# A change to a kernel

A Trainium2 kernel in Tile. Each change is traced through the code before it is run; then its result is given, and at the end why.

## The inputs

From the reference program:

~~~python
D_MODEL = 1024
BATCH = 1
SEQ = 512
DEPTH = 1
PLE_DIM = 256
D_FF = 4 * D_MODEL
EPS = 1e-6
RET_HEADS = 4
RET_DK = 128
RET_DV = 256
RET_CHUNK = 128
RET_QK = RET_HEADS * RET_DK
RET_V = RET_HEADS * RET_DV
ATT_PATTERNS = ((128, 1), (512, 4), (2048, 16))
N_GROUPS = len(ATT_PATTERNS)
ATT_HEADS = 4
ATT_HD = 128
ATT_W = ATT_HEADS * ATT_HD
ROPE_THETA = 10000.0
N_BRANCH = 2
IN_SIZES = (RET_QK, RET_QK, RET_V, RET_V,
            N_GROUPS * ATT_W, N_GROUPS * ATT_W, N_GROUPS * ATT_W,
            N_BRANCH * D_MODEL)
D_IN = int(sum(IN_SIZES))
IN_OFFSETS = tuple(int(o) for o in np.cumsum(IN_SIZES)[:-1])
kernel_name = "hybrid_gated_retention_dilated_attn_block"
_drawn_inputs = setup_inputs
def setup_inputs(seed: int = 0) -> dict:
    key = jax.random.key(seed)
    ks = jax.random.split(key, 20)
    f32 = jnp.float32
    def nrm(k, shape, scale):
        return jax.random.normal(k, shape, f32) * scale
    def gain(k, shape):
        return 1.0 + 0.02 * jax.random.normal(k, shape, f32)
    return {
        "x": nrm(ks[0], (BATCH, SEQ, D_MODEL), 1.0),
        "p": nrm(ks[1], (DEPTH, BATCH, SEQ, PLE_DIM), 1.0),
        "w_in": nrm(ks[2], (DEPTH, D_MODEL, D_IN), D_MODEL ** -0.5),
        "b_gate": nrm(ks[3], (DEPTH, N_BRANCH * D_MODEL), 0.01),
        "g_mix": gain(ks[4], (DEPTH, D_MODEL)),
        "q_gain": gain(ks[5], (DEPTH, N_GROUPS, ATT_HD)),
        "k_gain": gain(ks[6], (DEPTH, N_GROUPS, ATT_HD)),
        "ret_gn": gain(ks[7], (DEPTH, RET_V)),
        "w_ret_out": nrm(ks[8], (DEPTH, RET_V, D_MODEL), RET_V ** -0.5),
        "w_att_out": nrm(ks[9], (DEPTH, ATT_W, D_MODEL), ATT_W ** -0.5),
        "w_o": nrm(ks[10], (DEPTH, D_MODEL, D_MODEL), D_MODEL ** -0.5),
        "g_mlp": gain(ks[11], (DEPTH, D_MODEL)),
        "w_up": nrm(ks[12], (DEPTH, D_MODEL, D_FF), D_MODEL ** -0.5),
        "w_down": nrm(ks[13], (DEPTH, D_FF, D_MODEL), D_FF ** -0.5),
        "g_ple": gain(ks[14], (DEPTH, D_MODEL)),
        "w_ple_proj": nrm(ks[15], (DEPTH, PLE_DIM, D_MODEL), PLE_DIM ** -0.5),
        "w_ple_gate": nrm(ks[16], (DEPTH, D_MODEL, D_MODEL), D_MODEL ** -0.5),
    }
def setup_inputs(seed=0):
    import zlib
    import numpy as np
    out = dict(_drawn_inputs(seed))
    spreads = {}
    factors = {'b_gate': 28.29,
     'g_mix': 4.202,
     'q_gain': 39.781,
     'k_gain': 39.525,
     'ret_gn': 21.755,
     'g_mlp': 12.223,
     'g_ple': 200.0,
     'p': 8.0,
     'w_ple_proj': 8.0,
     'w_ple_gate': 8.0}
    for name, (base, spread) in spreads.items():
        noise = np.random.default_rng([zlib.crc32(name.encode()), seed]).standard_normal(out[name].shape)
        drawn = base * np.exp(spread * noise) if base else spread * noise
        out[name] = __import__('jax').numpy.asarray(drawn.astype(out[name].dtype))
    for name, factor in factors.items():
        out[name] = (out[name] * factor).astype(out[name].dtype)
    return out
~~~

## The kernel

This version passes the check below.

~~~python
from contextlib import ExitStack
import numpy as np
import concourse.bacc as bacc
import concourse.bass as bass
import concourse.tile as tile
from concourse import mybir
from concourse.bass_utils import run_bass_kernel_spmd
from concourse.masks import make_identity
F32 = mybir.dt.float32
F32R = mybir.dt.float32r
AF = mybir.ActivationFunctionType
ALU = mybir.AluOpType
AX = mybir.AxisListType
P = 128
S = 512
D = 1024
NT = S // P
KD = D // P
DFF = 4 * D
NF = DFF // 512
H = 4
HD = 128
NG = 3
DIL = 4
EPS = 1e-6
SCALE = HD ** -0.5
NEG = -3.0e38
WARM = 12
RQ, RK, RV, RG = 0, 512, 1024, 2048
AQ, AK, AV = 3072, 4608, 6144
GR, GA = 7680, 8704
def shape_constants():
    f = np.float32
    pos = np.arange(S, dtype=f)
    lin = np.arange(64, dtype=f) * f(1 / 63)
    ret = (1 / (10000.0 ** lin.astype(np.float64)).astype(f)).astype(f)
    rope = np.power(10000.0, (-np.arange(0, HD, 2, dtype=f) / f(HD)).astype(np.float64)).astype(f)
    cst = np.zeros((2, S, 2, HD), f)
    for n, fr in enumerate((rope, ret)):
        ang = (pos[:, None] * fr[None]).astype(np.float64)
        c, s = np.cos(ang).astype(f), np.sin(ang).astype(f)
        cst[n, :, 0] = np.concatenate([c, c], 1)
        cst[n, :, 1] = np.concatenate([-s, s], 1)
    i, j = np.arange(P)[:, None], np.arange(P)[None]
    mask = np.full((P, 4 * P), NEG, f)
    mask[:, 0:P][j >= i] = 0.0
    mask[:, P : 2 * P][j <= i] = 0.0
    mask[:, 2 * P : 3 * P][j <= i] = 0.0
    mask[:, 3 * P :][(j <= i) & ((i - j) % 4 == 0)] = 0.0
    log_g = np.log1p(-np.exp2(-5.0 - np.arange(H, dtype=np.float64)))
    d = np.arange(S)[None] - np.arange(P)[:, None]
    dec = np.exp(log_g[:, None, None] * np.maximum(d, 0)[None]) * (HD ** -0.5)
    dec = np.where(d[None] >= 0, dec, 0.0).astype(f)
    return {"c_rot": cst.reshape(2 * S, 2 * HD), "c_mask": mask, "c_dec": dec}
def R(ap):
    return ap.bitcast(F32R)
class Block:
    def __init__(self, ctx, tc, a):
        self.tc, self.nc, self.a = tc, tc.nc, a
        pool = lambda n, b, **k: ctx.enter_context(tc.tile_pool(name=n, bufs=b, **k))
        self.const = pool("const", 1)
        self.wraw = pool("wraw", 3)
        self.wsp = pool("wsp", 4)
        self.bigp = pool("bigp", 16)
        self.tmpp = pool("tmpp", 12)
        self.tabp = pool("tabp", 4)
        self.sm = pool("sm", 8)
        self.psg = pool("psg", 4, space=bass.MemoryType.PSUM)
        self.psa = pool("psa", 4, space=bass.MemoryType.PSUM)
        self.dram = pool("dram", 1, space=bass.MemoryType.DRAM)
        self.n = 0
        self.ev = 0
        self.clock = 0
        self.queue = []
        self.done = set()
        self.plan, self.raws, self.loaded, self.used = [], [], [], 0
    def later(self, lag, fn, key=None):
        self.queue.append((self.clock + lag, fn, key))
    def pop(self, i):
        _, fn, key = self.queue.pop(i)
        fn()
        if key is not None:
            self.done.add(key)
    def tick(self):
        self.clock += 1
        for i, (ready, _, _) in enumerate(self.queue):
            if ready <= self.clock:
                self.pop(i)
                return
    def force(self, key):
        while key not in self.done:
            self.pop(0)
    def nm(self, s):
        self.n += 1
        return f"{s}{self.n}"
    def big(self, s="b"):
        return self.bigp.tile([P, 4, 512], F32, tag="big", name=self.nm(s))
    def tmp(self, s="t"):
        return self.tmpp.tile([P, 512], F32, tag="tmp", name=self.nm(s))
    def small(self, w, s="s"):
        return self.sm.tile([P, w], F32, tag=f"sm{w}", name=self.nm(s))
    def bank(self, s="pa"):
        return self.psa.tile([P, 512], F32, tag="psa", name=self.nm(s))
    def gbank(self, s="pg"):
        return self.psg.tile([P, 512], F32, tag="psg", name=self.nm(s))
    def evac(self, out, in_):
        self.ev ^= 1
        if self.ev:
            self.nc.scalar.activation(out, in_, AF.Copy)
        else:
            self.nc.vector.tensor_copy(out, in_)
    AHEAD = 2
    def plan_rows(self, w, c0, nk, r0=0):
        for u in range(nk // 2):
            self.plan.append((w[r0 + 256 * u : r0 + 256 * (u + 1), c0 : c0 + 512], 2 * u if w is self.w_in else None))
    def plan_cols(self, w, c0, nk):
        for u in range(nk // 4):
            self.plan.append((w[512 * u : 512 * (u + 1), c0 : c0 + 256], 4 * u if w is self.w_in else None))
    def fetch(self, n):
        while len(self.raws) < min(len(self.plan), n):
            src, g0 = self.plan[len(self.raws)]
            raw = self.wraw.tile([P, 1024], F32, tag="raw", name=self.nm("raw"))
            k = src.shape[0] // P
            raw = raw.rearrange("p (k n) -> p k n", k=k)
            self.nc.sync.dma_start(raw, src.rearrange("(k p) n -> p k n", p=P))
            self.raws.append((raw, g0))
    def ahead(self, n):
        while len(self.loaded) < min(len(self.plan), self.used + n):
            self.fetch(len(self.loaded) + 1)
            self.loaded.append(self.split_unit(*self.raws[len(self.loaded)]))
    def units(self, n):
        self.ahead(n + (self.AHEAD if self.used else 0))
        out = self.loaded[self.used : self.used + n]
        self.used += n
        return out
    def split_unit(self, raw, g0):
        nc = self.nc
        k = raw.shape[1]
        hi = self.wsp.tile([P, 1024], F32, tag="whi", name=self.nm("whi")).rearrange("p (k n) -> p k n", k=k)
        lo = self.wsp.tile([P, 1024], F32, tag="wlo", name=self.nm("wlo")).rearrange("p (k n) -> p k n", k=k)
        if g0 is None:
            nc.scalar.activation(R(hi), raw, AF.Copy)
            nc.vector.tensor_tensor(R(lo), raw, hi, op=ALU.subtract)
        else:
            for i in range(k):
                g = self.gcol[:, g0 + i : g0 + i + 1]
                nc.scalar.activation(R(hi[:, i]), raw[:, i], AF.Copy, scale=g)
                nc.vector.scalar_tensor_tensor(R(lo[:, i]), raw[:, i], g, hi[:, i], op0=ALU.mult, op1=ALU.subtract)
        return R(hi), R(lo)
    def mm3(self, ps, sh, sl, mh, ml, first, last):
        t = self.nc.tensor
        t.matmul(ps, sh, mh, start=first, stop=False)
        t.matmul(ps, sh, ml, start=False, stop=False)
        t.matmul(ps, sl, mh, start=False, stop=last)
    def rows_gemm(self, act, nk, consume, perm=False, group=2, need=None, wave=False):
        banks = [None] * NT
        nu = nk // 2
        if wave:
            us = []
            for t, u in sorted(((t, u) for t in range(NT) for u in range(nu)), key=lambda p: (max(p), p)):
                if u == len(us):
                    us += self.units(1)
                need(t)
                if u == 0:
                    banks[t] = self.gbank()
                wh, wl = us[u]
                for k in range(2):
                    kk = 2 * u + k
                    sh, sl = self.stat(act, kk, t, perm)
                    self.mm3(banks[t], sh, sl, wh[:, k], wl[:, k], kk == 0, kk == nk - 1)
                if u == nu - 1:
                    consume(t, banks[t])
            return
        for u0 in range(0, nu, group):
            us = self.units(min(group, nu - u0))
            for t in range(NT):
                if need is not None:
                    need(t)
                if u0 == 0:
                    banks[t] = self.gbank()
                for u, (wh, wl) in enumerate(us):
                    for k in range(2):
                        kk = 2 * (u0 + u) + k
                        sh, sl = self.stat(act, kk, t, perm)
                        self.mm3(banks[t], sh, sl, wh[:, k], wl[:, k], kk == 0, kk == nk - 1)
                    if u0 + u < nu - 1:
                        self.tick()
                if u0 + len(us) == nu:
                    consume(t, banks[t])
                    self.tick()
    def stat(self, act, k, t, perm):
        out = []
        for part in act:
            c = part[k // 4][:, k % 4]
            out.append(R(c.rearrange("p (l r) -> p r l", r=DIL)[:, t] if perm else c[:, t * P : (t + 1) * P]))
        return out
    def cols_gemm(self, act, nk, consume):
        banks = [self.gbank(), self.gbank()]
        nu = nk // 4
        us = self.units(nu)
        for n in range(2):
            for u, (wh, wl) in enumerate(us):
                for k in range(4):
                    kk = 4 * u + k
                    c = slice(n * P, (n + 1) * P)
                    self.mm3(banks[n], wh[:, k, c], wl[:, k, c],
                             R(act[0][kk // 4][:, kk % 4]), R(act[1][kk // 4][:, kk % 4]),
                             kk == 0, kk == nk - 1)
                    if kk == nk - 1:
                        consume(n, banks[n])
                    if k % 2:
                        self.tick()
    def rstd(self, ss, w, count):
        v, r = self.small(w, "v"), self.small(w, "r")
        self.nc.vector.tensor_scalar(v, ss, 1.0 / count, EPS, op0=ALU.mult, op1=ALU.add)
        self.nc.gpsimd.tensor_tensor(r, v, self.mhalf[:, :w], op=ALU.pow)
        return r
    def split_T(self, src, t, gcol, c, dst):
        nc = self.nc
        for part in src:
            n = part.shape[1] // P
            ps = self.bank("pt")
            for k in range(n):
                nc.tensor.transpose(ps[:, k * P : (k + 1) * P], part[:, k * P : (k + 1) * P], self.ident)
            for k in range(n):
                if gcol is None:
                    break
                i, o = ps[:, k * P : (k + 1) * P], slice(t * P, (t + 1) * P)
                kk = c + k
                g = gcol(kk)
                hi, lo = dst[0][kk // 4][:, kk % 4, o], dst[1][kk // 4][:, kk % 4, o]
                nc.scalar.activation(R(hi), i, AF.Copy, scale=g)
                nc.vector.scalar_tensor_tensor(R(lo), i, g, hi, op0=ALU.mult, op1=ALU.subtract)
            if gcol is None:
                pv = ps.rearrange("p (k t) -> p k t", k=4)
                hi, lo = (d[c // 4][:, :, t * P : (t + 1) * P] for d in dst)
                nc.scalar.activation(R(hi), pv, AF.Copy)
                nc.vector.tensor_tensor(R(lo), pv, hi, op=ALU.subtract)
            c += n
    def norm_T(self, x, t, goff, dst, key, lag):
        nc = self.nc
        ss = self.small(2, "ss")
        for h in range(2):
            j = self.tmp("j")
            nc.scalar.activation(j, x[:, h * 512 : (h + 1) * 512], AF.Square, accum_out=ss[:, h : h + 1])
        s1 = self.small(1, "s1")
        nc.vector.tensor_tensor(s1, ss[:, 0:1], ss[:, 1:2], op=ALU.add)
        r = self.rstd(s1, 1, D)
        for h in range(2):
            y = self.tmp("y")
            nc.vector.tensor_scalar(y, x[:, h * 512 : (h + 1) * 512], r, None, op0=ALU.mult)
            gain = None if goff is None else lambda k: self.gcol[:, goff + k : goff + k + 1]
            self.later(lag, lambda y=y, h=h: self.split_T([y], t, gain, 4 * h, dst), (key, t, h))
    def new_act(self, nbig, s):
        return ([self.big(s + "h") for _ in range(nbig)], [self.big(s + "l") for _ in range(nbig)])
    def setup(self):
        nc, a = self.nc, self.a
        rows = self.const.tile([48, P], F32, name="rows")
        names = ("g_mix", "ret_gn", "g_mlp", "g_ple", "b_gate")
        def row_loads(ns):
            for n in ns:
                o, k = 8 * names.index(n), a[n].shape[1] // P
                nc.sync.dma_start(rows[o : o + k], a[n][0].rearrange("(k p) -> k p", p=P))
        row_loads(names[:1])
        self.x_tiles = []
        xb = [self.big("x") for _ in range(2)]
        for t in range(NT):
            v = xb[t // 2].rearrange("p (t c) n -> p t (c n)", t=2)[:, t % 2]
            for h in range(2):
                c = slice(h * 512, (h + 1) * 512)
                nc.sync.dma_start(v[:, c], a["x"][0, t * P : (t + 1) * P, c])
            self.fetch(min(t + 1, 3))
            self.x_tiles.append(v)
        self.ident = self.const.tile([P, P], F32, name="ident")
        make_identity(nc, self.ident)
        warm = self.tmp("warm")
        nc.vector.memset(warm, 0.0)
        wb, wps = warm.bitcast(mybir.dt.bfloat16), self.bank("warm")
        for _ in range(WARM):
            nc.tensor.matmul(wps, wb[:, :P], wb[:, :512], start=True, stop=True)
        self.mhalf = self.const.tile([P, H], F32, name="mhalf")
        nc.gpsimd.memset(self.mhalf, -0.5)
        self.gcol = self.const.tile([P, 48], F32, name="gcol")
        def turn(lo, hi):
            ps = self.bank()
            nc.tensor.transpose(ps[:, lo:hi], rows[lo:hi], self.ident[lo:hi, lo:hi])
            nc.vector.tensor_copy(self.gcol[:, lo:hi], ps[:, lo:hi])
        turn(0, 8)
        row_loads(names[1:])
        self.later(20, lambda: turn(0, 48))
        self.rot_c = self.big("rotc")
        rc = self.rot_c.rearrange("p (s u) (v e) -> p s (u v) e", s=2, v=2)
        for s in range(2):
            nc.sync.dma_start(rc[:, s], a["c_rot"][s * S : (s + 1) * S].rearrange("(t p) e -> p t e", p=P))
        self.rc = rc
        mg = self.big("mg")
        self.mask = mg[:, 0]
        nc.sync.dma_start(self.mask, a["c_mask"])
        gv = mg.rearrange("p a b -> p (a b)")[:, 512:].rearrange("p (n w) -> p n w", n=4)
        for n, name in enumerate(("q_gain", "k_gain")):
            g = a[name][0]
            nc.sync.dma_start(gv[:, 2 * n], bass.AP(tensor=g.tensor, offset=g.offset, ap=[[0, P], [1, NG * HD]]))
            for half in range(2):
                nc.sync.dma_start(
                    gv[:, 2 * n + 1].rearrange("p (g e) -> p g e", g=NG)[:, :, half * 64 : half * 64 + 64],
                    bass.AP(tensor=g.tensor, offset=g.offset + 64 * (1 - half), ap=[[0, P], [HD, NG], [1, 64]]))
        self.gains = gv
    def rotate(self, zn, C, Sn):
        nc = self.nc
        t1, t2, o = self.tmp("ro"), self.tmp("ro"), self.tmp("ro")
        v4 = lambda ap: ap.rearrange("p (h e) -> p h e", h=H)
        bc = lambda ap, w: ap.unsqueeze(1).to_broadcast([P, H, w])
        nc.gpsimd.tensor_tensor(v4(t1), v4(zn), bc(C, HD), op=ALU.mult)
        for half in range(2):
            o0, i0 = half * 64, 64 - half * 64
            nc.vector.tensor_tensor(v4(t2)[:, :, o0 : o0 + 64], v4(zn)[:, :, i0 : i0 + 64],
                                    bc(Sn[:, o0 : o0 + 64], 64), op=ALU.mult)
        nc.vector.tensor_tensor(o, t1, t2, op=ALU.add)
        return o
    def heads_T(self, rots, perm, lag):
        out = self.big("hT")
        def head(h):
            ps = self.bank("ph")
            for t in range(NT):
                self.nc.tensor.transpose(ps[:, t * P : (t + 1) * P], rots[t][:, h * HD : (h + 1) * HD], self.ident)
            if perm:
                self.evac(out[:, h].rearrange("p (r l) -> p r l", r=DIL), ps.rearrange("p (l r) -> p r l", r=DIL))
            else:
                self.evac(out[:, h], ps)
        for h in range(H):
            self.later(lag, lambda h=h: head(h))
        return out
    def tables(self, g, n):
        C = self.tabp.tile([P, NT, HD], F32, tag="tab", name=self.nm("C"))
        Sn = self.tabp.tile([P, NT, HD], F32, tag="tab", name=self.nm("S"))
        for o, part, gi in ((C, 0, 2 * n), (Sn, 1, 2 * n + 1)):
            self.nc.gpsimd.tensor_tensor(
                o, self.rc[:, 0, :, part * HD : (part + 1) * HD],
                self.gains[:, gi, g * HD : (g + 1) * HD].unsqueeze(1).to_broadcast([P, NT, HD]), op=ALU.mult)
        return C, Sn
    def att_proj(self, g, n, **kw):
        nc = self.nc
        C, Sn = self.tables(g, n)
        rots = []
        def consume(t, ps):
            ss = self.small(H, "ss")
            j = self.tmp("j")
            for h in range(H):
                c = slice(h * HD, (h + 1) * HD)
                nc.scalar.activation(j[:, c], ps[:, c], AF.Square, accum_out=ss[:, h : h + 1])
            r = self.rstd(ss, H, HD)
            zn = self.tmp("zn")
            nc.vector.tensor_tensor(zn.rearrange("p (h e) -> p h e", h=H), ps.rearrange("p (h e) -> p h e", h=H),
                                    r.unsqueeze(2).to_broadcast([P, H, HD]), op=ALU.mult)
            rots.append(self.rotate(zn, C[:, t], Sn[:, t]))
        self.rows_gemm(self.hT, KD, consume, **kw)
        return self.heads_T(rots, g > 0, 8)
    def v_proj(self, perm):
        v = self.big("v")
        self.rows_gemm(self.hT, KD, lambda t, ps: self.evac(v[:, t], ps), perm=perm)
        return v
    def softmax(self, sc, w, nh, mask, m, l):
        nc = self.nc
        s, e = self.tmp("sm"), self.tmp("se")
        sv = s[:, : nh * w].rearrange("p (h e) -> p h e", h=nh)
        nc.vector.tensor_tensor(sv, sc[:, : nh * w].rearrange("p (h e) -> p h e", h=nh),
                                mask.unsqueeze(1).to_broadcast([P, nh, w]), op=ALU.add)
        nc.vector.tensor_reduce(m, sv, axis=AX.X, op=ALU.max)
        nb = self.small(nh, "nb")
        nc.vector.tensor_scalar(nb, m, -SCALE, None, op0=ALU.mult)
        for h in range(nh):
            c = slice(h * w, (h + 1) * w)
            nc.scalar.activation(e[:, c], s[:, c], AF.Exp, bias=nb[:, h : h + 1], scale=SCALE,
                                 accum_out=l[:, h : h + 1])
        return e
    def transpose4(self, e):
        ps = self.bank("pe")
        for k in range(4):
            self.nc.tensor.transpose(ps[:, k * P : (k + 1) * P], e[:, k * P : (k + 1) * P], self.ident)
        pT = self.tmp("pT")
        self.evac(pT, ps)
        return pT
    def attention(self, g, **kw):
        nc = self.nc
        qT = self.att_proj(g, 0, **kw)
        kT = self.att_proj(g, 1)
        v = self.v_proj(g > 0)
        oT = self.big("oT")
        st = self.const.tile([P, NT, 2, H], F32, name=f"st{g}")
        def scores(r):
            m, l = st[:, r, 0], st[:, r, 1]
            rs = slice(r * P, (r + 1) * P)
            es, pTs = [], []
            wide = g == 0 and r > 0
            if not wide:
                sc = self.bank("sc")
                for h in range(H):
                    nc.tensor.matmul(sc[:, h * P : (h + 1) * P], qT[:, h, rs], kT[:, h, rs], start=True, stop=True)
                es.append(self.softmax(sc, P, H, self.mask[:, 128 * (g + 1) : 128 * (g + 2)], m, l))
            else:
                for hp in range(2):
                    sc = self.bank("sc")
                    for h in range(2):
                        nc.tensor.matmul(sc[:, h * 256 : (h + 1) * 256], qT[:, 2 * hp + h, rs],
                                         kT[:, 2 * hp + h, (r - 1) * P : (r + 1) * P], start=True, stop=True)
                    hs = slice(2 * hp, 2 * hp + 2)
                    es.append(self.softmax(sc, 256, 2, self.mask[:, 0:256], m[:, hs], l[:, hs]))
            for e in es:
                self.later(6, lambda e=e: pTs.append(self.transpose4(e)))
            self.later(10, lambda: values(r, wide, pTs), ("att", g, r))
        def values(r, wide, pTs):
            po = self.bank("po")
            for h in range(H):
                if wide:
                    blocks = [(r - 1 + b, pTs[h // 2][:, (2 * (h % 2) + b) * P : (2 * (h % 2) + b + 1) * P])
                              for b in range(2)]
                else:
                    blocks = [(r, pTs[0][:, h * P : (h + 1) * P])]
                for b, (vt, pt) in enumerate(blocks):
                    nc.tensor.matmul(po[:, h * P : (h + 1) * P], v[:, vt, h * HD : (h + 1) * HD], pt,
                                     start=b == 0, stop=b == len(blocks) - 1)
            pv = po.rearrange("p (h i) -> p h i", h=H)
            if g > 0:
                self.evac(oT[:, :, r * P : (r + 1) * P], pv)
            else:
                ov = oT.rearrange("p h (q a l) -> p h q a l", q=DIL, a=NT)
                self.evac(ov[:, :, :, r], pv.rearrange("p h (l q) -> p h q l", q=DIL))
        for r in range(NT):
            self.later(2, lambda r=r: scores(r))
        return oT, st
    def to_strided(self, st):
        nc = self.nc
        d = self.dram.tile([S, 2 * H], F32, name="st_dram")
        nc.sync.dma_start(d.rearrange("(a u) c -> u a c", u=P), st.rearrange("p a k h -> p a (k h)"))
        out = self.const.tile([P, NT, 2, H], F32, name="st0p")
        nc.sync.dma_start(out.rearrange("p r k h -> p (r k h)"), d.rearrange("(l r) c -> l (r c)", r=DIL))
        return out
    def merge(self, groups, oh, ol):
        nc = self.nc
        groups[0] = (groups[0][0], self.to_strided(groups[0][1]))
        t3 = lambda s: self.sm.tile([P, NT, H], F32, tag="sm16", name=self.nm(s))
        M, den = t3("M"), None
        ms = [st[:, :, 0] for _, st in groups]
        ls = [st[:, :, 1] for _, st in groups]
        nc.vector.tensor_tensor(M, ms[0], ms[1], op=ALU.max)
        M2 = t3("M")
        nc.vector.tensor_tensor(M2, M, ms[2], op=ALU.max)
        es = []
        for g in range(NG):
            d, e, w = t3("d"), t3("e"), t3("w")
            nc.vector.tensor_tensor(d, ms[g], M2, op=ALU.subtract)
            nc.scalar.activation(e, d, AF.Exp, scale=SCALE)
            nc.vector.tensor_tensor(w, e, ls[g], op=ALU.mult)
            es.append(e)
            if den is None:
                den = w
            else:
                n = t3("n")
                nc.vector.tensor_tensor(n, den, w, op=ALU.add)
                den = n
        inv = t3("inv")
        nc.vector.reciprocal(inv, den)
        cs = []
        for g in range(NG):
            c = t3("c")
            nc.vector.tensor_tensor(c, es[g], inv, op=ALU.mult)
            cs.append(c)
        accs = [None] * H
        nat = lambda ap: ap.rearrange("p (l r) -> p r l", r=DIL)
        def weigh(h, g):
            self.force(("att", g, NT - 1))
            ps = self.bank("pc")
            for r in range(DIL):
                nc.tensor.transpose(ps[:, r * P : (r + 1) * P],
                                    cs[g][:, r, h : h + 1].to_broadcast([P, P]), self.ident)
            t = self.tmp("mt")
            nc.vector.tensor_tensor(t, groups[g][0][:, h], ps, op=ALU.mult)
            if g == 0:
                accs[h] = t
                return
            n = self.tmp("mt")
            nc.gpsimd.tensor_tensor(n, accs[h], t, op=ALU.add)
            accs[h] = n
            if g == NG - 1:
                av = n.rearrange("p (r l) -> p r l", r=DIL)
                nc.scalar.activation(R(nat(oh[:, h])), av, AF.Copy)
                nc.vector.tensor_tensor(R(nat(ol[:, h])), av, nat(oh[:, h]), op=ALU.subtract)
        for h in range(H):
            for g in range(NG):
                self.later(8, lambda h=h, g=g: weigh(h, g), ("O", h, g))
    def ret_proj(self):
        rots = []
        def consume(t, ps):
            z = self.tmp("rz")
            self.nc.scalar.activation(z, ps, AF.Copy)
            rots.append(self.rotate(z, self.rc[:, 1, t, :HD], self.rc[:, 1, t, HD:]))
        self.rows_gemm(self.hT, KD, consume)
        return self.heads_T(rots, False, 7)
    def retention(self):
        nc = self.nc
        dec = self.big("dec")
        nc.sync.dma_start(dec, self.a["c_dec"].rearrange("h p c -> p h c"))
        qT = self.ret_proj()
        kT = self.ret_proj()
        A = ([], [])
        for pr in range(2):
            v = self.v_proj(False)
            G = self.big("G")
            def consume(t, ps):
                s = self.tmp("sg")
                nc.scalar.activation(s, ps, AF.Sigmoid)
                nc.vector.tensor_tensor(G[:, t], s, ps, op=ALU.mult)
            self.rows_gemm(self.hT, KD, consume)
            for part in A:
                part.append(self.big("A"))
            for hh in range(2):
                self.ret_head(2 * pr + hh, qT, kT, v, G, dec, A)
        return A
    def ret_head(self, h, qT, kT, v, G, dec, A):
        nc = self.nc
        c = slice((h % 2) * 256, (h % 2) * 256 + 256)
        sT = []
        def scores(j):
            w = S - j * P
            sc = self.bank("rs")
            nc.tensor.matmul(sc[:, :w], kT[:, h, j * P : (j + 1) * P], qT[:, h, j * P :], start=True, stop=True)
            t = self.tmp("rsT")
            nc.vector.tensor_tensor(t[:, :w], sc[:, :w], dec[:, h, :w], op=ALU.mult)
            sT.append(t)
        def values(i):
            y = self.bank("ry")[:, :256]
            ss = self.small(1, "ss")
            for j in range(i + 1):
                nc.tensor.matmul(y, sT[j][:, (i - j) * P : (i - j + 1) * P], v[:, j, c], start=j == 0, stop=j == i)
            At = self.tmp("At")
            nc.scalar.activation(At[:, 256:], y, AF.Square, accum_out=ss)
            r = self.rstd(ss, 1, 256)
            nc.vector.scalar_tensor_tensor(At[:, :256], y, r, G[:, i, c], op0=ALU.mult, op1=ALU.mult)
            self.later(3, lambda: self.split_T([At[:, :256]], i, lambda k: self.gcol[:, 8 + k : 9 + k], 2 * h, A),
                       ("A", h, i))
        for j in range(NT):
            self.later(0, lambda j=j: scores(j))
        for i in range(NT):
            self.later(2, lambda i=i: values(i))
    def mix(self, A, O):
        nc = self.nc
        mx = self.new_act(2, "m")
        for c in range(0, 4, 2):
            parts = {}
            for br, act, nk, bo in (("a", O, H, 40), ("r", A, KD, 32)):
                for cc in (c, c + 1):
                    sg = []
                    def gate(n, ps):
                        s = self.tmp("gs")
                        b = bo + 2 * cc + n
                        nc.scalar.activation(s, ps, AF.Sigmoid, bias=self.gcol[:, b : b + 1])
                        sg.append(s)
                    def branch(n, ps):
                        t = self.tmp("gt")
                        nc.vector.tensor_tensor(t, sg[n], ps, op=ALU.mult)
                        kk = 2 * cc + n
                        if br == "a":
                            parts[kk] = t
                            return
                        m = self.tmp("gm")
                        nc.gpsimd.tensor_tensor(m, t, parts[kk], op=ALU.add)
                        hi, lo = mx[0][kk // 4][:, kk % 4], mx[1][kk // 4][:, kk % 4]
                        nc.scalar.activation(R(hi), m, AF.Copy)
                        nc.vector.tensor_tensor(R(lo), m, hi, op=ALU.subtract)
                    self.cols_gemm(self.hT, KD, gate)
                    for h in range(H):
                        if br == "a":
                            self.force(("O", h, NG - 1))
                        else:
                            for i in range(NT):
                                self.force(("A", h, i))
                    self.cols_gemm(act, nk, branch)
        return mx
    def plan_mix(self):
        for c in range(0, 4, 2):
            for gate, w, nk in ((GA, self.a["w_att_out"][0], H), (GR, self.a["w_ret_out"][0], KD)):
                for cc in (c, c + 1):
                    self.plan_cols(self.w_in, gate + 256 * cc, KD)
                    self.plan_cols(w, 256 * cc, nk)
    def tail(self, mx):
        nc, a = self.nc, self.a
        xb = [self.big("x1") for _ in range(2)]
        xs = [xb[t // 2].rearrange("p (t c) n -> p t (c n)", t=2)[:, t % 2] for t in range(NT)]
        for t in range(NT):
            nc.sync.dma_start(xs[t], a["x"][0, t * P : (t + 1) * P])
        def add(half):
            def f(t, ps):
                v = xs[t][:, half * 512 : (half + 1) * 512]
                nc.vector.tensor_tensor(v, v, ps, op=ALU.add)
            return f
        pT = self.big("pT")
        for t in range(NT):
            pt = self.tmp("p")
            nc.sync.dma_start(pt[:, :256], a["p"][0, 0, t * P : (t + 1) * P])
            def turn(t=t, pt=pt):
                ps = self.bank("pp")
                for k in range(2):
                    nc.tensor.transpose(ps[:, k * P : (k + 1) * P], pt[:, k * P : (k + 1) * P], self.ident)
                hi, lo = pT[:, 0:2, t * P : (t + 1) * P], pT[:, 2:4, t * P : (t + 1) * P]
                pv = ps[:, :256].rearrange("p (k t) -> p k t", k=2)
                nc.scalar.activation(R(hi), pv, AF.Copy)
                nc.vector.tensor_tensor(R(lo), pv, hi, op=ALU.subtract)
            self.later(4, turn, ("p", t))
        self.rows_gemm(mx, KD, add(0))
        h2 = self.new_act(2, "h2")
        def last(t, ps):
            add(1)(t, ps)
            self.norm_T(xs[t], t, 16, h2, "h2", 4)
        self.rows_gemm(mx, KD, last)
        pp = [self.big("pp") for _ in range(2)]
        for half in range(2):
            self.rows_gemm(([pT[:, 0:2]], [pT[:, 2:4]]), 2, lambda t, ps: self.evac(pp[half][:, t], ps),
                           need=lambda t: self.force(("p", t)))
        for t in range(NT):
            for h in range(2):
                self.force(("h2", t, h))
        h3 = None
        us = {}
        for f in range(NF + 1):
            if f < NF:
                u = self.new_act(1, "u")
                us[f] = u
                for c in range(2):
                    def act(n, ps):
                        r, q = self.tmp("ur"), self.tmp("uq")
                        nc.scalar.activation(r, ps, AF.Relu)
                        nc.gpsimd.tensor_tensor(q, r, r, op=ALU.mult)
                        hi, lo = u[0][0][:, 2 * c + n], u[1][0][:, 2 * c + n]
                        nc.scalar.activation(R(hi), q, AF.Copy)
                        nc.vector.tensor_tensor(R(lo), q, hi, op=ALU.subtract)
                    self.cols_gemm(h2, KD, act)
            if f > 0:
                ub = us.pop(f - 1)
                for half in range(2):
                    cons = add(half)
                    if f == NF and half == 1:
                        h3 = self.new_act(2, "h3")
                        def cons(t, ps):
                            add(1)(t, ps)
                            self.norm_T(xs[t], t, 24, h3, "h3", 3)
                    self.rows_gemm(ub, 4, cons)
        out = self.a["out"][0]
        for half in range(2):
            def fin(t, ps):
                for q in range(2):
                    i = slice(q * 256, (q + 1) * 256)
                    c = slice(half * 512 + q * 256, half * 512 + (q + 1) * 256)
                    s, o = self.tmp("fs"), self.tmp("fo")
                    nc.scalar.activation(s[:, i], ps[:, i], AF.Sigmoid)
                    nc.vector.tensor_tensor(o[:, i], s[:, i], pp[half][:, t, i], op=ALU.mult)
                    nc.vector.tensor_tensor(s[:, i], o[:, i], xs[t][:, c], op=ALU.add)
                    nc.sync.dma_start(out[t * P : (t + 1) * P, c], s[:, i])
            self.rows_gemm(h3, KD, fin, need=lambda t: self.force(("h3", t, 1)), group=(4, 2)[half])
    def make_plan(self):
        a, w = self.a, self.w_in
        for g in range(NG):
            for c in (AQ, AK, AV):
                self.plan_rows(w, c + 512 * g, KD)
        for c in (RQ, RK, RV, RG, RV + 512, RG + 512):
            self.plan_rows(w, c, KD)
        self.plan_mix()
        for half in range(2):
            self.plan_rows(a["w_o"][0], 512 * half, KD)
        for half in range(2):
            self.plan_rows(a["w_ple_proj"][0], 512 * half, 2)
        for f in range(NF + 1):
            if f < NF:
                for c in range(2):
                    self.plan_cols(a["w_up"][0], 512 * f + 256 * c, KD)
            if f > 0:
                for half in range(2):
                    self.plan_rows(a["w_down"][0], 512 * half, 4, 512 * (f - 1))
        for half in range(2):
            self.plan_rows(a["w_ple_gate"][0], 512 * half, KD)
    def run(self):
        self.w_in = self.a["w_in"][0]
        self.make_plan()
        self.setup()
        self.hT = self.new_act(2, "h")
        normed = []
        def need(t):
            while len(normed) < min(t + 2, NT):
                n = len(normed)
                self.norm_T(self.x_tiles[n], n, None, self.hT, "h", 0)
                normed.append(n)
            with self.tc.high_priority():
                self.force(("h", t, 1))
        groups = [self.attention(g, **({"need": need, "wave": True} if g == 0 else {})) for g in range(NG)]
        oh, ol = self.big("oh"), self.big("ol")
        self.later(12, lambda: self.merge(groups, oh, ol))
        A = self.retention()
        mx = self.mix(A, ([oh], [ol]))
        self.tail(mx)
        assert self.used == len(self.plan) and not self.queue
_INS = ["x", "p", "w_in", "b_gate", "g_mix", "q_gain", "k_gain", "ret_gn", "w_ret_out", "w_att_out", "w_o",
        "g_mlp", "w_up", "w_down", "g_ple", "w_ple_proj", "w_ple_gate"]
def kernel(**inputs):
    nc = bacc.Bacc("TRN2", target_bir_lowering=False, num_devices=1)
    data = {n: np.ascontiguousarray(inputs[n]) for n in _INS}
    data.update(shape_constants())
    arrays, aps = {}, {}
    for n, v in data.items():
        arrays[f"in_{n}"] = v
        aps[n] = nc.dram_tensor(f"in_{n}", v.shape, mybir.dt.from_np(v.dtype), kind="ExternalInput").ap()
    aps["out"] = nc.dram_tensor("out_0", (1, S, D), F32, kind="ExternalOutput").ap()
    with tile.TileContext(nc) as tc:
        with ExitStack() as ctx:
            Block(ctx, tc, aps).run()
    r = run_bass_kernel_spmd(nc, [arrays], core_ids=[0])
    return r.results[0]["out_0"]
~~~

## The check

Each version is built for the chip and then run in the instruction-level simulator with its race detector on. The run must end, and the outputs must be finite and agree with the reference within bounds. A version can fail by a data race, a semaphore race, a deadlock, NaN or inf, wrong values, a read of memory that it has not written, or a refusal by the build. The simulator fills memory that was never written with NaN and refuses most reads of bytes that still belong to an earlier tile. Tile gives a tile its slot at its first write; tiles of one tag take their slots in the order in which the code first writes them, while other ready work may be reordered; a deadlock over slots is found when the kernel is built.

## Change 1, to the kernel above

~~~diff
--- before.py
+++ after.py
@@ -152,15 +152,12 @@
         t.matmul(ps, sh, mh, start=first, stop=False)
         t.matmul(ps, sh, ml, start=False, stop=False)
         t.matmul(ps, sl, mh, start=False, stop=last)
-    def rows_gemm(self, act, nk, consume, perm=False, group=2, need=None, wave=False):
+    def rows_gemm(self, act, nk, consume, perm=False, group=2, need=None, wave=None):
         banks = [None] * NT
         nu = nk // 2
-        if wave:
+        if wave is not None:
             us = []
-            for t, u in sorted(((t, u) for t in range(NT) for u in range(nu)), key=lambda p: (max(p), p)):
-                if u == len(us):
-                    us += self.units(1)
-                need(t)
+            def part(t, u):
                 if u == 0:
                     banks[t] = self.gbank()
                 wh, wl = us[u]
@@ -170,6 +167,22 @@
                     self.mm3(banks[t], sh, sl, wh[:, k], wl[:, k], kk == 0, kk == nk - 1)
                 if u == nu - 1:
                     consume(t, banks[t])
+            for m in range(NT):
+                with ExitStack() as st:
+                    st.enter_context(self.tc.manual_schedule(engines={mybir.EngineType.Activation}))
+                    wave(m)
+                    us += self.units(1)
+                    if m < NT - 1:
+                        for t in range(m):
+                            part(t, m)
+                    self.force(("h", m, 1))
+                    if m < NT - 1:
+                        for u in range(m + 1):
+                            part(m, u)
+            for t in range(NT - 1):
+                part(t, NT - 1)
+            for u in range(nu):
+                part(NT - 1, u)
             return
         for u0 in range(0, nu, group):
             us = self.units(min(group, nu - u0))
@@ -287,7 +300,7 @@
             nc.vector.tensor_copy(self.gcol[:, lo:hi], ps[:, lo:hi])
         turn(0, 8)
         row_loads(names[1:])
-        self.later(20, lambda: turn(0, 48))
+        self.turn_rows = lambda: turn(0, 48)
         self.rot_c = self.big("rotc")
         rc = self.rot_c.rearrange("p (s u) (v e) -> p s (u v) e", s=2, v=2)
         for s in range(2):
@@ -383,6 +396,8 @@
     def attention(self, g, **kw):
         nc = self.nc
         qT = self.att_proj(g, 0, **kw)
+        if g == 0:
+            self.later(4, self.turn_rows)
         kT = self.att_proj(g, 1)
         v = self.v_proj(g > 0)
         oT = self.big("oT")
@@ -682,15 +697,8 @@
         self.make_plan()
         self.setup()
         self.hT = self.new_act(2, "h")
-        normed = []
-        def need(t):
-            while len(normed) < min(t + 2, NT):
-                n = len(normed)
-                self.norm_T(self.x_tiles[n], n, None, self.hT, "h", 0)
-                normed.append(n)
-            with self.tc.high_priority():
-                self.force(("h", t, 1))
-        groups = [self.attention(g, **({"need": need, "wave": True} if g == 0 else {})) for g in range(NG)]
+        norm = lambda t: self.norm_T(self.x_tiles[t], t, None, self.hT, "h", 0)
+        groups = [self.attention(g, **({"wave": norm} if g == 0 else {})) for g in range(NG)]
         oh, ol = self.big("oh"), self.big("ol")
         self.later(12, lambda: self.merge(groups, oh, ol))
         A = self.retention()
~~~

### Trace

1. The hunks, in the diff's order.
 - `rows_gemm` signature: `wave=None` replaces `wave=False`, and the branch is taken on `wave is not None`.
 - The wave body: `units(1)` and `need(t)` leave the sorted loop and the matmul body becomes `part(t, u)`. It touches the psg banks, tags `whi`/`wlo` (`wsp`, 4 slots each) and hT.
 - New driver: for m = 0..3 a block under `manual_schedule(engines={mybir.EngineType.Activation})` runs `wave(m)`, `units(1)`, parts and a force. The parts for u = 3 or t = 3 come after the last block.
 - `setup`: `turn(0, 48)` is stored instead of queued (one psa bank, `rows`, `gcol`).
 - `attention`: for g = 0 it is queued with lag 4 after the q projection.
 - `run`: `need`, `normed` and `high_priority` go; `norm` calls `norm_T` for one t.

2. Arguments. `attention(0, wave=norm)` passes `wave` through `att_proj(0, 0, **kw)` to `rows_gemm(self.hT, KD, consume, **kw)`. `att_proj(g, 1)` gets no kw, so only the q projection of group 0 takes this branch. nk = 8 gives nu = 4 = NT. Inside it, `part` reads `us`, `banks` and `act`, all bound before the first call. This hunk closes at `banks = [None] * NT` and `us = []`.

3. Does the new nest cover each pair (t, u) once and in accumulation order? m=0: part(0,0). m=1: (0,1), (1,0), (1,1). m=2: (0,2), (1,2), (2,0), (2,1), (2,2). m=3: none inside. After: (0,3), (1,3), (2,3), then (3,0)..(3,3). That is 16 pairs. For every t, u=0 is first with `kk == 0` as start and u=3 is last with kk=7 as stop. The four open groups sit in four separate psg tiles, so no start flag clears another group's bits. The arithmetic closes.

4. Is hT written, under its name, before each part reads it? In block m, `wave(m)` queues two `split_T` closures with keys ("h", m, 0) and ("h", m, 1), and `self.force(("h", m, 1))` pops both before `part(m, ·)`. In m=1, `part(0, 1)` reads t=0, which was forced in m=0. The queue has no older entry now, since the turn was taken out. Code order is right.

5. Does the later `turn(0, 48)` still precede its users? `rows` gets 8+8+8+8+16 = 48 rows before it. Columns 8 and up are first read as `self.gcol[:, 8 + k : 9 + k]` in retention and 32..47 in `mix`. The turn is queued after the four `heads_T` entries and before the group-0 k projection, whose `rows_gemm` ticks many times, so it is popped well before retention. It rewrites columns 0..7 with the same values while weight splits read them; both go through tiles that Tile tracks. Closed by `self.later(4, self.turn_rows)` standing ahead of `kT = self.att_proj(g, 1)`.

6. How many units does each `units(1)` split? `self.ahead(n + (self.AHEAD if self.used else 0))` fills `loaded` up to used + that number.
 - m=0: used 0, ahead(1): unit 0. used becomes 1.
 - m=1: ahead(3), up to 4: units 1, 2, 3. used becomes 2.
 - m=2: ahead(3), up to 5: unit 4. used becomes 3.
 - m=3: ahead(3), up to 6: unit 5. used becomes 4.
 Units 0..3 are the AQ weights; 4 and 5 belong to AK, the next projection.

7. Raw slots: `wraw` has 3. Unit 3's raw takes the slot of unit 0, released by unit 0's split, which is earlier on every engine. Unit 4 takes unit 1's, again split earlier. This closes.

8. Split slots: `self.wsp = pool("wsp", 4)`, so `whi` holds four. Units 0..3 fill them. Unit 4's `whi` needs the slot of unit 0, and unit 5's the slot of unit 1. Last reader of unit 0 is `part(3, 0)` and of unit 1 is `part(3, 1)`, both after all blocks. What does `part(3, 0)` wait for? Its stationary operand is hT at t=3, whose high half is written by `nc.scalar.activation(R(hi), pv, AF.Copy)` in `split_T`. That transposes y, which depends on r, which depends on the two `AF.Square` activations with `accum_out`. All of the chain's scalar-engine work is in block m=3.

9. Scalar-engine work in code order, from block 2:
 - block 2: Square x2 (t=2); split unit 4 (2 activations with scale g); split_T copies for t=2 (2).
 - block 3: Square x2 (t=3); split unit 5 (2); split_T copies for t=3 (2).
 Question: can unit 4's activation be placed before its slot is free? It is the first write of that `whi`, so it waits for release of unit 0, hence for `part(3, 0)`, hence for the last four activations of block 3. These stand after it in the list.

10. How did the earlier version survive the same slot wait? Its `units(1)` at (0, 2) also emitted unit 4 before the t=3 work, but Activation work was free to be reordered, and `with self.tc.high_priority()` raised the split_T work. The stalled split stayed behind while ready hT work went on. The new code removes that block and names Activation in `manual_schedule`. The builder's definition is not printed; the call's name and engine argument indicate that Activation's work in the block is kept in the written order.

11. Might separate blocks escape, if order holds only within one block? Block 3 alone: split unit 5 precedes the split_T copies of t=3, inserted by `us += self.units(1)` before `self.force(("h", m, 1))`. Unit 5 needs unit 1's slot, released by `part(3, 1)`, which reads hT at t=3, written by those copies. The cycle is complete inside one block: split 5 → slot of unit 1 → part(3,1) → split_T(3) → behind split 5. Block 2 also has split 4 ahead of split_T(2), and `part(2, ·)` needs the latter. So the cross-block reading is not needed.

12. Could the first write of unit 5 be on another engine and so release the cycle? In `split_unit` the first instruction on `hi` is the activation; the Vector op reads `hi[:, i]` afterwards. The slot wait falls on the scalar queue. The Trainium skill states ScalarE's queue is strict FIFO, so a placed, waiting activation would not be overtaken on the chip either.

13. Remaining places. PSUM: psg holds four banks for t=0..3, exactly four, and `consume` of t=0 can run after `part(0, 3)`. psa is used for `pt` and the warm bank, four slots with prompt readers. Temporaries: j, j, y, y per norm on 12 slots, released by split_T's transposes. In block m=1, units 1..3 use empty slots. None of these closes another cycle.

14. Weighing. Data flow, accumulation and gcol timing hold. The prominent fault is the fixed Activation order against four split slots: six units are split before t=3's hT copies, while units 0 and 1 cannot be released until the h=0 one of those copies exists. If the order is kept as named, the cycle occurs on every schedule and should be found at build as a slot deadlock. The one reservation is the unprinted meaning of `manual_schedule`.

Verdict before the run: it deadlocks (chance of passing: 17 in 100).

### Result

The version deadlocked.

~~~text
DeadlockException: Deadlock detected!
Tile C187_901 (needed by I-903, InstTensorTensor from kernel.py::350) is waiting for a slot of tag 'tab' of pool 'tabp' (bufs=4); all of that tag's slots are held by C109_498, C15_147, S110_499, S16_148.
Tile whi57_286 (needed by I-288, InstActivation from kernel.py::147) is waiting for a slot of tag 'whi' of pool 'wsp' (bufs=4); all of that tag's slots are held by whi25_168, whi38_213, whi40_219, whi43_227.
Tile raw114_510 (needed by I-511, InstDMACopy from kernel.py::125) is waiting for a slot of tag 'raw' of pool 'wraw' (bufs=3); all of that tag's slots are held by raw111_502, raw56_284, raw70_355.
Tile pa119_544 (needed by I-545, InstMatmult from kernel.py::299) is waiting for a slot of tag 'psa' of pool 'psa' (bufs=4); all of that tag's slots are held by pt59_304, pt60_311, pt73_363, pt74_370.
If the tiles on a line above must be live at the same time, raise bufs= for their tag or give some of them another tag.
  line 719, in kernel: with tile.TileContext(nc) as tc:
~~~

## Trying a fix

Steps 8 to 11 found it: `whi57_286` is unit 4's split in block 2; `whi25_168`, `whi38_213`, `whi40_219` and `whi43_227` are units 0 to 3. The repair must keep splits 4 and 5 out of the ordered blocks; capping the look-ahead suffices.

~~~diff
--- before.py
+++ after.py
@@ -129,6 +129,6 @@
             self.fetch(len(self.loaded) + 1)
             self.loaded.append(self.split_unit(*self.raws[len(self.loaded)]))
-    def units(self, n):
-        self.ahead(n + (self.AHEAD if self.used else 0))
+    def units(self, n, most=AHEAD):
+        self.ahead(n + (most if self.used else 0))
         out = self.loaded[self.used : self.used + n]
         self.used += n
@@ -172,5 +172,5 @@
                     st.enter_context(self.tc.manual_schedule(engines={mybir.EngineType.Activation}))
                     wave(m)
-                    us += self.units(1)
+                    us += self.units(1, min(self.AHEAD, nu - 1 - m))
                     if m < NT - 1:
                         for t in range(m):
~~~

The caps for m=1, 2, 3 are 2, 1, 0, so `loaded` stops at four units, exactly the four `whi` and `wlo` slots. Units 4 to 7 are split by the k projection, after every part that reads units 0 to 3 has been written. Block 1's order is unchanged. The remaining risk is the later turn of `gcol` or some other slot order that the first deadlock hid; neither shows a cycle in the code. Chance of passing: 87 in 100.

The patched version passed the check.

The pass confirms that with splits 4 and 5 outside the blocks no deadlock remains; it was not run on a chip. The patch cures the fault and keeps the Activation order; it moves the loads and splits of units 4 and 5 later in the code. "must keep splits 4 and 5 out of the ordered blocks" is too strong: both could stand in block 3 after its `split_T` copies, an untested alternative.

## Why change 1 failed

The deciding rule comes from the code and the message: in an ordered block, a first write that finds all of its tag's slots held may not stand ahead of ordered work if every tile holding them has a reader that still needs such work. Block 2 closes a cycle alone, since units 0 to 3 are also read by `part(2, 0)` to `part(2, 3)`, each of which needs one of the copies behind split 4. Before the change, free reordering of Activation let those copies pass the waiting split.

On a chip. The build stops while the instructions are being ordered, so no program exists and nothing reaches a chip.

The trace in hindsight. Step 8 found the slot shortage, and step 11 decided the case by closing the cycle inside one block. Step 9 is false in "hence for the last four activations of block 3": of these four, `part(3, 0)` needs only the `split_T` copy of t=3 with h=0, since it reads kk = 0 and 1 from the first big tile of hT; it needs neither the copy with h=1 nor the two of split 5. Step 13 is false in "four slots with prompt readers": pt59, pt60, pt73 and pt74 hold all four psa slots, their readers being blocked; its psa list also omits the bank of `turn(0, 8)`, and the `j` tiles are released by their own Squares, not by `split_T`'s transposes. Steps 10 and 14 rested on the unprinted `manual_schedule`. The deadlock supports the reading that it fixes Activation order; the patched version keeps the call and passes, which agrees with that reading but does not prove it. Held pt73 and pt74 indicate that the order does not run across blocks, as step 11 allowed for.

To carry over. When a change fixes one engine's order over a block that also prefetches, count the prefetch tiles against their tag's `bufs`, and check that no slot-waiting first write stands ahead of ordered work while every tile holding its tag's slots has a reader that still needs such work.
